# A change to a kernel

A Trainium2 kernel in raw Bass. Each change is traced through the code before it is run; then its result is given, and at the end why.

## The inputs

From the reference program:

~~~python
D_MODEL = 1024
BATCH = 1
SEQ = 256
DEPTH = 2
GRID_W = 64
CTX_LEN = 256
Q_BLOCK = 128
ROPE_BASE = 10000.0
EPS = 1e-6
MLA_HEADS = 8
MLA_NOPE = 64
MLA_ROPE = 32
MLA_QK = MLA_NOPE + MLA_ROPE
MLA_V = 64
MLA_Q_RANK = 384
MLA_KV_RANK = 256
GQA_HEADS = 8
GQA_KV_HEADS = 2
GQA_GROUP = GQA_HEADS // GQA_KV_HEADS
GQA_DIM = 64
FOUR_GROUPS = 4
FOUR_GROUP_DIM = 128
FOUR_WIDTH = FOUR_GROUPS * FOUR_GROUP_DIM
D_FF = 2816
CONV_W = 3
N_BRANCH = 3
KV_COLS = MLA_KV_RANK + MLA_ROPE + 2 * GQA_KV_HEADS * GQA_DIM
Q_COLS = MLA_Q_RANK + GQA_HEADS * GQA_DIM
FOUR_START = KV_COLS + Q_COLS
GATE_START = FOUR_START + FOUR_WIDTH
IN_COLS = GATE_START + N_BRANCH * D_MODEL
A_HEADS = 8
A_HEAD_DIM = 64
A_WIDTH = A_HEADS * A_HEAD_DIM
DILATED_PATTERNS = ((128, 1), (512, 4), (2048, 16))
A_HALF_STEPS = 64
A_BLOCK = 64
REL_BUCKETS = 32
REL_MAX_DISTANCE = 1024
B_HEADS = 4
B_KEY_DIM = 128
B_VAL_DIM = 256
B_K_WIDTH = B_HEADS * B_KEY_DIM
B_V_WIDTH = B_HEADS * B_VAL_DIM
CHUNK = 32
def setup_inputs(seed=0):
    out = dict(first_inputs(seed))
    for name, value in second_inputs(seed + 1).items():
        if name != "x":
            out[name + "_2"] = value
    return out
def setup_inputs(seed=0):
    import zlib
    import numpy as np
    out = dict(_drawn_inputs(seed))
    spreads = {}
    factors = {'ctx': 2.968,
     'b_mod': 3.808,
     'g_norm1': 8.0,
     'g_norm2': 6.056,
     'g_cq': 8.0,
     'g_ckv': 8.0,
     'g_qn_mla': 8.0,
     'g_kn_mla': 8.0,
     'g_qn_gqa': 8.0,
     'g_kn_gqa': 8.0,
     'conv_b': 8.0,
     'gla_gate_up_2': 2.674,
     'gla_gate_bias_2': 7.741,
     'gla_norm_2': 28.764,
     'hgrn_lower_bounds_2': 8.0,
     'hgrn_norm_2': 25.542,
     'rel_bias_2': 8.0}
    for name, (base, spread) in spreads.items():
        noise = np.random.default_rng([zlib.crc32(name.encode()), seed]).standard_normal(out[name].shape)
        drawn = base * np.exp(spread * noise) if base else spread * noise
        out[name] = __import__('jax').numpy.asarray(drawn.astype(out[name].dtype))
    for name, factor in factors.items():
        out[name] = (out[name] * factor).astype(out[name].dtype)
    return out
~~~

## The kernel

This version passes the check below. Parts that the changes do not touch are left out, as marked.

~~~python
from contextlib import ExitStack
import concourse.bass as bass
import numpy as np
from concourse import mybir
F32 = mybir.dt.float32
F32R = mybir.dt.float32r
U32 = mybir.dt.uint32
ALU = mybir.AluOpType
ACT = mybir.ActivationFunctionType
AX = mybir.AxisListType
P = 128
D = 1024
KD = D // P
SEQ = 256
DEPTH = 2
EPS = 1e-6
LN_EPS = 1e-5
HEADS = 8
NOPE, ROPE, MLA_QK, MLA_V = 64, 32, 96, 64
Q_RANK, KV_RANK = 384, 256
GQA_KV, GQA_DIM = 2, 64
AT_CKV, AT_KROPE, AT_KG, AT_VG = 0, 256, 288, 416
AT_CQ, AT_QG, AT_FOUR, AT_GATE = 544, 928, 1440, 1952
KV_COLS = AT_CQ
# ... lines 25 to 30 stand in the diff
MOD_TILES = MOD // P
GRID_W = 64
ROPE_BASE = 10000.0
A_DIM = 64
A_WIDTH = HEADS * A_DIM
B_HEADS, B_KEY, B_VAL = 4, 128, 256
GATE_RANK = 16
MIX = A_WIDTH + B_HEADS * B_VAL
# ... lines 39 to 62 left out
GEMM_BANKS = 4
# ... lines 64 to 75 left out
class Units:
# ... lines 77 to 89 left out
    def reads_now(self, b, back=0):
        n = self.reads[b] - back
        return n if self.loop is None or not self.loop[2][b] else self.loop[0] * self.loop[2][b] + n
# ... lines 93 to 97 left out
    def leave(self, times):
        _, events, per, made, reads = self.loop
# ... lines 100 to 103 left out
class Tally:
    def __init__(self, sem):
        self.sem, self.n, self.loop = sem, 0, None
# ... lines 107 to 114 left out
    def leave(self, times):
        _, per, n = self.loop
# ... lines 117 to 147 left out
def two_block_kernel(nc, a, out):
    ctx = ExitStack()
    with ctx:
        def sb(name, shape, dt=F32):
            return ctx.enter_context(nc.sbuf_tensor(name, shape, dt))
        def sem(name):
            return ctx.enter_context(nc.semaphore(name))
# ... lines 155 to 157 left out
        dft_d = sb("dft_d", [P, 2, P])
# ... lines 159 to 171 left out
        RAW, SPLIT, ACTS, X = (sum(SIZES[:i]) for i in range(4))
# ... lines 173 to 184 left out
        def view(at, *shape):
            return shaped(rows(P, at, int(np.prod(shape))), shape)
        def rounded(name, at, *shape):
            n = int(np.prod(shape))
            assert at + n <= WORK, (at, shape)
            return shaped(nc.alloc_sbuf_tensor_at(name, [P, n], F32R, offset=arena_at + 4 * at)[:, :], shape)
        def parts(name, at, *shape):
            return (rounded(name + "_coarse", at, *shape), rounded(name + "_fine", at + int(np.prod(shape)), *shape))
# ... lines 193 to 217 left out
        proj = view(X + 8192, 4, AT_GATE)
        latkv = view(X + 20096, 2, 512)
        pr, prT = view(X + 18048, 2, 512), view(X + 19072, 2, 512)
        lat_n = view(X + 18048, 2, D)
        o_sb = view(X + 20096, D)
        rope_p = view(X + 19328, 2, HEADS * ROPE)
        squared = [view(X + 21120, 768), view(X + 18816, 512)]
# ... lines 225 to 231 stand in the diff
        sg = view(X + 16384, 3, 512)
        tmp = view(X + 17920, 2, 512)
        y_sum = view(X + 18944, 2, 512)
        mT = view(X, KF, 512)
        mT_parts = (rounded("ffn_mid_coarse", X + KF * 512, KF, 512), rounded("ffn_mid_fine", X, KF, 512))
        conv_a, conv_v = view(X + 2 * KF * 512, 2, 512), view(X + 2 * KF * 512 + 1024, 2, 512)
        gate_b = [view(X + 18432, 2, D), view(X + 2 * KF * 512, 2, D)]
# ... lines 239 to 269 left out
        first_loaded = sem("first_loaded")
        x_loaded, ctx_loaded, loaded = sem("x_loaded"), sem("ctx_loaded"), sem("loaded")
        landed = [sem(f"weights_landed{i}") for i in range(RING)]
        first_landed = [sem(f"first_landed{i}") for i in range(RING, FIRST_MOD)]
        coarse_ready, fine_ready = sem("coarse_ready"), sem("fine_ready")
        gemm_done = sem("gemm_done")
        bank_read = [sem(f"bank_read{i}") for i in range(GEMM_BANKS)]
        dve_done, act_done = sem("dve_done"), sem("act_done")
        banks_cleared = sem("banks_cleared")
        silu_ready, diff_ready, diff_saved = sem("silu_ready"), sem("diff_ready"), sem("diff_saved")
        mid_ready, mid_coarse = sem("mid_ready"), sem("mid_coarse")
        mod_ready, gates_saved, gates_loaded = sem("mod_ready"), sem("gates_saved"), sem("gates_loaded")
        x_done = sem("x_done")
# ... lines 283 to 289 stand in the diff
        scores_done, max_done, exp_done = sem("scores_done"), sem("max_done"), sem("exp_done")
        pT_done, pT_copied, biased = sem("pT_done"), sem("pT_copied"), sem("biased")
        conv_mid, silu_done, m_done = sem("conv_mid"), sem("silu_done"), sem("m_done")
        bias_loaded, up_cleared, up_loaded = sem("bias_loaded"), sem("up_cleared"), sem("up_loaded")
        tri_loaded, ln_loaded, ln_root = sem("tri_loaded"), sem("ln_loaded"), sem("ln_root")
        abs_ready, lng_ready, gate_ready = sem("abs_ready"), sem("lng_ready"), sem("gate_ready")
        d_ready, exps_ready = sem("d_ready"), sem("exps_ready")
        qe_ready, kd_ready, qd_ready = sem("qe_ready"), sem("kd_ready"), sem("qd_ready")
        span2_ready, span3_ready, crossed = sem("span2_ready"), sem("span3_ready"), sem("crossed")
        scan_read, o_sq, y_ready = sem("scan_read"), sem("o_sq"), sem("y_ready")
        f_ready, lb_ready, lb_diff = sem("f_ready"), sem("lb_ready"), sem("lb_diff")
        out_saved = sem("out_saved")
# ... lines 302 to 309 left out
        def _(pe):
# ... lines 311 to 313 left out
            seen = {s: Tally(s) for s in (xn_ready, h_ready, h_even, nrm_ready, gqa_ready, exp_done, pT_copied, biased, m_done,
                                          qe_ready, kd_ready, qd_ready, span2_ready, span3_ready, o_sq, y_ready)}
# ... lines 316 to 320 left out
            def release():
                slot_release.append(("mm", u.made))
            def split_weights(k, n, loads=1):
# ... lines 324 to 326 left out
                slot_release.append(("fine", fine.n))
                return [w[:, p, 0:k * n].rearrange("p (k n) -> p k n", k=k) for w in (w_co, w_fi)]
            def begin():
                b = u.bank()
                if u.loop is not None or u.reads[b] > 1:
                    pe.wait_ge(bank_read[b], u.reads_now(b, 1))
# ... lines 333 to 336 left out
            def evacuated(reads=None):
                for b in range(GEMM_BANKS):
                    if u.reads[b]:
                        pe.wait_ge(bank_read[b], u.reads_now(b) if reads is None else reads[b])
            def seen_next(s, by=1):
                pe.wait_ge(s, seen[s].next(by))
# ... lines 343 to 422 left out
            def first_transposes(pair):
                for b, n in first_copied[2 * pair:2 * pair + 2]:
                    pe.wait_ge(bank_read[b], n)
# ... lines 426 to 432 left out
            def mod_chunk(last=False):
                if mod_copied:
                    pe.wait_ge(bank_read[mod_copied[-1][0]], mod_copied[-1][1])
# ... lines 436 to 440 left out
            def norm(nt, project=False, started=0):
# ... lines 442 to 475 left out
            def mla_transposes(kind, t, src, copied):
                if kind == "k" or t < ROPED_TILES:
                    seen_next(nrm_ready)
                else:
                    for b, n in copied:
                        pe.wait_ge(bank_read[b], n)
# ... lines 482 to 486 left out
            def heads_prep(l):
                tiles = prep_tiles(l)
                def products(kind, t):
# ... lines 490 to 492 left out
                    for half in range(2):
# ... lines 494 to 498 left out
                        copied.append((b, u.reads[b]))
# ... lines 500 to 511 left out
            def attend(l):
# ... lines 513 to 521 left out
                def value(i, kt):
                    br, h = i // 8 % 2, i % 8
                    at = AT_VG + (h // 4) * 64 if br else (AT_CKV if h < 4 else AT_CQ) + (h % 4) * 64
                    return proj[:, kt, at:at + 64]
# ... lines 526 to 530 left out
                heads_loop(16 * items_of(l), score, value, pr, prT, keys_of, exp_done, mod_chunk, MOD_FILLS if l == 0 else (), after)
# ... lines 532 to 570 left out
                end(mm)
            def fourier(l):
                pe.wait_ge(dft_loaded, 16 * (l + 1))
                times = items_of(l) // 2 * FOUR_GROUPS
                copied = []
                for j in range(times + 1):
                    if j < times:
                        s, g = divmod(j, FOUR_GROUPS)
# ... lines 579 to 585 stand in the diff
                    if j >= 1:
                        b, n = copied[j - 1]
# ... lines 588 to 595 stand in the diff
                n = items_of(l) * P
                def gate(pieces):
                    ps = begin()
                    for k, (w, r) in enumerate(pieces):
                        mm = three(ps[:, 0:n], [v[:, r, :] for v in w], [v[:, k, 0:n] for v in hT], k == 0, k == KD - 1)
                        if r == MERGE_ROWS - 1:
                            end(mm)
                    end(mm)
                with pe.Fori(0, KD // 2) as i:
                    enter_loop(i, 12, 14, [3, 4, 3, 4], True)
                    for _ in range(2):
# ... lines 607 to 611 left out
                        for b in range(3):
                            ps = begin()
                            for k in range(4):
                                o, acts = ps[:, 0:n], [v[:, k, 0:n] for v in foT]
# ... lines 616 to 625 left out
            def ffn_up(l):
                n = items_of(l) * P
                def second_normed():
                    seen_next(h_even)
                    seen_next(h_ready)
                def pair(head=False):
                    for first in range(2):
                        w = split_weights(KD, COLS)
                        if head and first == 0 and n > SEQ:
                            accs = [begin() for _ in range(2)]
                            for s in range(n // SEQ):
                                second_normed()
                                for j in range(2):
                                    for k in range(KD):
                                        at = slice(s * SEQ, (s + 1) * SEQ)
# ... lines 641 to 656 left out
            def ffn_down(l):
# ... lines 658 to 660 left out
                with pe.Fori(0, D // WIDE) as i:
                    enter_loop(i, nt, parts_n - 1 + nt, [1] * parts_n, True)
                    k0, accs = 0, []
                    for part, rows in enumerate(DOWN_ROWS):
                        w = split_weights(rows, WIDE)
                        pe.wait_ge(m_done, made + k0 + rows)
                        for t in range(nt):
                            if part == 0:
                                accs.append(begin())
# ... lines 670 to 725 left out
            def scan_scores(d):
# ... lines 727 to 731 left out
                for j, (h, t) in enumerate(tiles):
                    c = h * SEQ + t * P
                    nc.tensor.matmul(ps[:, j * P:(j + 1) * P], e_k[:, c:c + P], e_q[:, c:c + P], start=True, stop=True,
                                     skip_group_check=True)
# ... lines 736 to 757 left out
            def scan_out(V, v, banks, scored):
                evacuated(scored)
                units = GROUP * V // P
                for un in range(units):
# ... lines 762 to 764 left out
                    for t in range(2):
                        for src in range(2):
                            mm = nc.tensor.matmul(ps[:, c0 + t * P:c0 + (t + 1) * P], v[:, src, vcol:vcol + P],
                                                  sT[:, int(src != t), src * GROUP + h, :], start=(src == 0), stop=(src == 1),
                                                  skip_group_check=True)
# ... lines 770 to 874 left out
        def _(act):
# ... lines 876 to 886 left out
            def take():
                b = u.bank()
                act.wait_ge(gemm_done, u.event())
                return b, pb[b]
# ... lines 891 to 894 left out
            def read(ins, b):
                ins.then_inc(bank_read[b], 1)
            def step(ins):
                ins.then_inc(act_done, 1)
                done.next()
            def settle():
                act.wait_ge(act_done, done.now())
            def evacuated():
                for b in range(GEMM_BANKS):
                    if u.reads[b]:
                        act.wait_ge(bank_read[b], u.reads_now(b))
            def seen_next(s, by=1):
                act.wait_ge(s, seen[s].next(by))
# ... lines 908 to 910 left out
            def split(size, loads=1, ahead=0):
# ... lines 912 to 915 left out
                nc.scalar.copy(w_co[:, p, 0:size], raw_w[:, s, 0:size]).then_inc(coarse_ready, 1)
                coarse.next()
            def coarse_of(dst):
                b, ps = take()
                n = dst.shape[1] * dst.shape[2]
                nc.scalar.copy(dst, ps[:, 0:n].rearrange("p (k t) -> p k t", k=dst.shape[1])).then_inc(act_coarse, 1)
# ... lines 922 to 937 left out
            def norm(l, second, nt, updates):
# ... lines 939 to 947 left out
                for t in range(nt):
# ... lines 949 to 960 left out
                    act.wait_ge(bank_read[b], u.reads_now(b))
                    settle()
                    nc.scalar.copy(hT[0][:, 0:4, t * P:(t + 1) * P], affine[:, t % 2, 0:4, :]).then_inc(h_coarse, 1)
# ... lines 964 to 1016 left out
            def gain_columns():
                act.wait_ge(gains_ready, 1)
                for l in range(DEPTH):
# ... lines 1020 to 1026 left out
                    act.wait_ge(bank_read[b], u.reads_now(b))
# ... lines 1028 to 1040 left out
            def heads_prep(l):
                tiles = prep_tiles(l)
                def raw_of(s):
                    kind, t = tiles[s]
                    dst = raw[s % 2]
                    if kind == "q":
                        for half in range(2):
                            b, ps = take()
                            read(nc.scalar.copy(dst[:, half * 384:(half + 1) * 384], ps[:, 0:384]), b)
                            act.wait_ge(bank_read[b], u.reads_now(b))
# ... lines 1051 to 1059 left out
                    kr = proj[:, t, AT_KROPE:AT_KROPE + ROPE].rearrange("p (o d) -> p o d", o=1).to_broadcast([P, HEADS, ROPE])
                    step(nc.scalar.copy(rv[:, :, NOPE:MLA_QK], kr))
                def squares_of(s):
# ... lines 1063 to 1066 left out
                    nc.scalar.activation(squared[1][:, 0:n], proj[:, t, at:at + n], ACT.Square).then_inc(sq_ready, 1)
# ... lines 1068 to 1079 left out
                def turned_mla(kind, t):
                    gain = 2 * int(kind == "k") + int(t < ROPED_TILES)
                    for h0 in range(0, HEADS, 4):
                        dst = kT[:, h0:h0 + 4, t * P:(t + 1) * P] if kind == "k" else qT[t][:, 0, h0:h0 + 4, :]
                        b, ps = take()
                        read(nc.scalar.activation(dst[0:MLA_QK], ps[0:MLA_QK, :].rearrange("p (h t) -> p h t", h=4), ACT.Identity,
                                                  scale=gain_cols[0:MLA_QK, l, gain:gain + 1]), b)
                def turned_gqa(kind, t):
                    def copy(dst, src, rows_of):
                        if t < ROPED_TILES:
                            return nc.scalar.copy(dst, src)
                        gain = 4 + int(kind == "k")
                        return nc.scalar.activation(dst, src, ACT.Identity, scale=gain_cols[rows_of, l, gain:gain + 1])
                    b, ps = take()
                    if kind == "k":
                        read(copy(kT[:, HEADS, t * P:(t + 1) * P], ps[:, 0:P], slice(0, P)), b)
                    else:
                        per = HEADS // GQA_KV
                        for g in range(GQA_KV):
                            rows_of = slice(g * GQA_DIM, (g + 1) * GQA_DIM)
                            m = copy(qT[t][rows_of, 1, g * per:(g + 1) * per, :],
# ... lines 1101 to 1103 left out
                        read(m, b)
# ... lines 1105 to 1115 left out
            def attend(l):
                def after(i):
                    if i % 16 == 15:
                        for half in range(2):
                            coarse_of(oT[0][:, i // 16, 4 * half:4 * half + 4, :])
                heads_loop(16 * items_of(l), pr, prT, lambda i: 512 if i < 32 else 256, None, mod_chunk,
                           MOD_FILLS if l == 0 else (), after, True)
            def heads_loop(heads, p_sb, pT_sb, keys_of, s_in, fill, fills, after, scaled=False):
                made = []
                for i in range(heads + 2):
# ... lines 1126 to 1136 left out
                    if i >= 2:
# ... lines 1138 to 1140 left out
                        if i >= 4:
                            act.wait_ge(gemm_done, made[i - 4])
                        nc.scalar.copy(pT_sb[:, J % 2, 0:nk], pb[6 + J % 2][:, 0:nk]).then_inc(pT_copied, 1)
                    if i in fills:
                        fill()
                    if i >= 2:
                        skip()
                        made.append(u.made)
# ... lines 1149 to 1161 stand in the diff
                with act.Fori(0, KD // 2) as i:
                    u.enter(i, 12, 14)
                    ring.enter(i, [4, 3, 4, 3])
                    coarse.enter(i, 4)
                    for f in range(2):
                        split(SLOT, 4)
                        for br in range(3):
                            if br == 2:
                                u.event()
                                split(SLOT, 3)
                            b, ps = take()
                            b1 = (u.turn - 4) % GEMM_BANKS
                            act.wait_ge(bank_read[b1], u.reads_now(b1))
                            read(nc.scalar.activation(sg[:, br, 0:n], ps[:, 0:n], ACT.Sigmoid), b)
# ... lines 1176 to 1184 left out
            def ffn_up(l):
                ns = items_of(l) // 2
                n = items_of(l) * P
                def middle(acc, j, c):
                    b, ps = take()
# ... lines 1190 to 1192 left out
                    return b, u.reads_now(b)
                def pair(f, used):
# ... lines 1195 to 1198 left out
                    for j, (b, v) in enumerate(taps):
                        act.wait_ge(bank_read[b], v)
# ... lines 1201 to 1240 left out
            [ring.next() for _ in range(RING)]
# ... lines 1242 to 1246 left out
            for l in range(DEPTH):
                norm(l, 0, 4, updates)
# ... lines 1249 to 1301 left out
            def scan_norm(banks, scale, bufs=norm_bufs[0]):
                osb, osq, _ = bufs
# ... lines 1304 to 1347 left out
            def log_gate_step(c):
                for d in range(2):
# ... lines 1350 to 1355 left out
                    elif c == 2:
                        settle()
                        nc.scalar.activation(z, z, ACT.Ln, bias=1.0).then_inc(abs_ready, 1)
# ... lines 1359 to 1449 left out
                    features_out(ACT.Sigmoid, input_half(g + 2, C_K))
                    features(ACT.Sigmoid, input_half(g + 2, C_K + 1))
                    log_gates(g + 2)
            out_tail(None)
        @block.vector
        def _(dve):
            u = Units()
            done = Tally(dve_done)
# ... lines 1458 to 1464 stand in the diff
                dve.wait_ge(gemm_done, u.event())
                return b, pb[b]
            def skip(n=1):
                for _ in range(n):
                    u.bank()
                    u.event()
            def read(ins, b):
                ins.then_inc(bank_read[b], 1)
            def step(ins):
                ins.then_inc(dve_done, 1)
                done.next()
            def settle():
                dve.wait_ge(dve_done, done.now())
            def link(ins):
                step(ins)
                settle()
            def evacuated():
                for b in range(GEMM_BANKS):
                    if u.reads[b]:
                        dve.wait_ge(bank_read[b], u.reads_now(b))
            def seen_next(s, by=1):
                dve.wait_ge(s, seen[s].next(by))
            def copy_out(dst, m=P, n=512):
                b, ps = take()
                read(nc.vector.tensor_copy(dst, ps[0:m, 0:n]), b)
            def fine(size):
# ... lines 1491 to 1493 left out
                nc.vector.tensor_tensor(w_fi[:, p, 0:size], raw_w[:, s, 0:size], w_co[:, p, 0:size].bitcast(F32),
                                        ALU.subtract).then_inc(fine_ready, 1)
            def fine_of(acts, k0, k, t0, t):
                b, ps = take()
                seen_next(act_coarse)
                read(nc.vector.tensor_tensor(acts[1][:, k0:k0 + k, t0:t0 + t],
                                             ps[:, 0:k * t].rearrange("p (k t) -> p k t", k=k),
                                             acts[0][:, k0:k0 + k, t0:t0 + t].bitcast(F32), ALU.subtract), b)
            def split_here(parts, src):
                link(nc.vector.tensor_copy(parts[0], src))
                return nc.vector.tensor_tensor(parts[1], src, parts[0].bitcast(F32), ALU.subtract)
            def later():
                b = u.bank()
                return b, u.event(), u.reads_now(b)
# ... lines 1508 to 1510 left out
            def mod_out(unit, l, c, n):
                b, ps = made(unit)
                at = slice(2 * c, 2 * (c + n))
# ... lines 1514 to 1516 left out
                link(nc.vector.tensor_reduce(mod_t[:, l, at, :], strips, AX.X, ALU.add))
                read(nc.vector.tensor_tensor(mod_t[:, l, at, :], mod_t[:, l, at, :], bias, ALU.add), b)
# ... lines 1519 to 1523 left out
            def mod_chunk(units=None, last=False):
                units = units or mod_units(last)
                if filled[0] > FIRST_MOD:
                    mod_out(units[0], *divmod(filled[0] - 1, MOD_CHUNKS), 1)
                if not last:
# ... lines 1529 to 1531 left out
                    read(nc.vector.tensor_copy(mod_row, ps[0:MOD_ROWS, 0:COLS]), b)
            def gains(l, second):
                sec, g = (4, T_G2) if second else (1, T_G1)
                gain = cols[:, 2 * l, g:g + KD].rearrange("p (k s) -> p k s", s=1).to_broadcast([P, KD, 2])
                return nc.vector.scalar_tensor_tensor(out=mod_gain[:, l, second, :, :], in0=mod_t[:, l, sec * KD:(sec + 1) * KD, :],
                                                      scalar=1.0, in1=gain, op0=ALU.add, op1=ALU.mult)
            def xn_of(t):
                nc.vector.tensor_scalar(xn[:, t % 2, :], x_tok[:, t, :], small[:, 8 + t:9 + t], None, ALU.mult).then_inc(xn_ready, 1)
            def norm_begin(t0, t1):
                seen_next(roots_ready)
                link(nc.vector.reciprocal(small[:, 8 + t0:8 + t1], small[:, 4 + t0:4 + t1]))
            def norm(l, second, nt, first=None, started=0):
# ... lines 1544 to 1558 left out
            def norm_out(l, t, second, used, unit=None):
# ... lines 1560 to 1576 left out
                dve.wait_ge(bank_read[b], reads)
                settle()
                at = slice(t * P, (t + 1) * P)
                if second and t % 2 == 0:
                    nc.vector.tensor_copy(hT[0][:, 4:8, at], affine[:, t % 2, 4:8, :]).then_inc(h_half, 1)
# ... lines 1582 to 1585 left out
                nc.vector.tensor_tensor(hT[1][:, :, at], affine[:, t % 2, :, :], hT[0][:, :, at].bitcast(F32),
                                        ALU.subtract).then_inc(h_ready, 1)
# ... lines 1588 to 1620 left out
            def latents(l):
                full = items_of(l)
                used = []
                def turned(t):
# ... lines 1625 to 1643 left out
            def heads_prep(l):
# ... lines 1645 to 1668 left out
                def rotate_gqa(s):
# ... lines 1670 to 1682 left out
                    step(nc.vector.tensor_tensor(ov[:, 0], av[:, 0], bv[:, 1], ALU.subtract))
                    return nc.vector.tensor_tensor(ov[:, 1], av[:, 1], bv[:, 0], ALU.add)
# ... lines 1685 to 1691 left out
                for s, (kind, t) in enumerate(tiles):
# ... lines 1693 to 1713 left out
                    elif kind == "q":
                        src = proj[:, t, AT_QG:AT_QG + HEADS * GQA_DIM]
# ... lines 1716 to 1720 left out
                    else:
                        link(nc.vector.reciprocal(small[:, 64:74], small[:, 16:26]))
# ... lines 1723 to 1725 left out
                        src = keys if roped else proj[:, t, AT_KG:AT_KG + GQA_KV * GQA_DIM].rearrange("p (h d) -> p h d", h=GQA_KV)
# ... lines 1727 to 1731 left out
            def attend(l):
                def after(i):
                    if i % 16 == 15:
                        for half in range(2):
                            fine_of([v[:, i // 16] for v in oT], 4 * half, 4, 0, P)
                heads_loop(16 * items_of(l), lambda i: 512 if i < 32 else 256, lambda i: o_sb[:, i % 16 * 64:i % 16 * 64 + 64], None,
                           mod_chunk, MOD_FILLS if l == 0 else (), after, True)
            def heads_loop(heads, keys_of, dst, bias, fill, fills, after, scaled=False):
                for i in range(heads + 3):
                    if i < heads:
# ... lines 1742 to 1745 left out
                        if bias is not None:
                            if i >= 2:
                                dve.wait_ge(exp_done, J - 2)
                            nc.vector.scalar_tensor_tensor(out=s_sb[:, J % 2, :], in0=src, scalar=A_DIM ** -0.5, in1=bias(i),
                                                           op0=ALU.mult, op1=ALU.add).then_inc(biased, 1)
# ... lines 1751 to 1754 left out
                        if scaled:
                            link(largest)
# ... lines 1757 to 1759 left out
                    if i >= 3:
                        b, ps = take()
                        J = n_max[0] - 3 if i < heads else n_max[0] - (heads + 2 - i)
                        link(nc.vector.reciprocal(small[:, 84 + J % 4:85 + J % 4], small[:, 52 + J % 4:53 + J % 4]))
                        read(nc.vector.tensor_scalar(dst(i - 3), ps[:, 0:64],
                                                     small[:, 84 + J % 4:85 + J % 4], None, ALU.mult), b)
                        after(i - 3)
                    if i in fills:
                        fill()
            def fourier(l):
                times = items_of(l) // 2 * FOUR_GROUPS
                for j in range(times + 1):
                    if j < times:
# ... lines 1773 to 1779 stand in the diff
                    u.enter(i, 12, 14)
                    done.enter(i, 6)
                    coarse.enter(i, 4)
                    for f in range(2):
                        fine(SLOT)
                        sigmoids = []
                        for br in range(3):
                            b = u.bank()
                            u.event()
                            sigmoids.append((b, u.reads_now(b)))
# ... lines 1790 to 1792 left out
                        for br in range(3):
                            b, ps = take()
                            dve.wait_ge(bank_read[sigmoids[br][0]], sigmoids[br][1])
                            dst = tmp[:, br - 1, 0:n] if br else y
                            read(nc.vector.tensor_tensor(dst, sg[:, br, 0:n], ps[:, 0:n], ALU.mult), b)
                            dve.wait_ge(bank_read[b], u.reads_now(b))
                            if br:
                                link(nc.vector.tensor_tensor(y, y, dst, ALU.add))
                        split_here([v[:, bass.ds(i * 2 + f, 1), 0:n] for v in yT],
# ... lines 1802 to 1805 left out
            def add_to_x(use, t, c, s, b, ps, k):
                gates, pieces = gate_b[use], piece[use]
                read(nc.vector.tensor_tensor(pieces[:, k % 2, :], ps[:, 0:WIDE], gates[:, s, bass.ds(c, WIDE)], ALU.mult), b)
                dve.wait_ge(bank_read[b], u.reads_now(b))
                xs = x_tok[:, t, bass.ds(c, WIDE)]
                nc.vector.tensor_tensor(xs, xs, pieces[:, k % 2, :], ALU.add).then_inc(x_done, 1)
                n_x[0] += 1
            def mix_out(l):
                for c in range(D // WIDE):
# ... lines 1815 to 1819 left out
                    for t in range(items_of(l)):
                        b, ps = take()
# ... lines 1822 to 1826 left out
            def ffn_up(l):
                ns = items_of(l) // 2
                n = items_of(l) * P
                def taps(f, acc, j):
                    b, ps = take()
# ... lines 1832 to 1834 left out
                    link(nc.vector.scalar_tensor_tensor(out=a_s[:, :, 1:SEQ], in0=u_s[:, :, 0:SEQ - 1],
                                                        scalar=cols[:, 2 * l, bass.ds(f + T_TAP0, 1)],
                                                        in1=a_s[:, :, 1:SEQ], op0=ALU.mult, op1=ALU.add))
                    read(nc.vector.scalar_tensor_tensor(out=a_s[:, :, 0:SEQ - 1], in0=u_s[:, :, 1:SEQ],
                                                        scalar=cols[:, 2 * l + 1, bass.ds(f + T_TAP2, 1)],
                                                        in1=a_s[:, :, 0:SEQ - 1], op0=ALU.mult, op1=ALU.add), b)
                    return b
                def pair(f):
# ... lines 1843 to 1846 left out
                    for j in range(2):
                        b = taps(f + j + KF, conv_v, j)
                        dve.wait_ge(bank_read[b], u.reads_now(b))
# ... lines 1850 to 1907 left out
            dve.wait_ge(bank_read[b], u.reads_now(b))
# ... lines 1909 to 1920 left out
            dve.wait_ge(bank_read[(u.turn - 1) % GEMM_BANKS], u.reads_now((u.turn - 1) % GEMM_BANKS))
# ... lines 1922 to 1960 left out
            def decays(d, g):
# ... lines 1962 to 1970 left out
                nc.vector.tensor_tensor(lv, rv[:, :, end:end + 1].to_broadcast(shape), rv, ALU.subtract).then_inc(d_ready, 1)
                nc.vector.tensor_tensor(mv, rv, rv[:, :, ref:ref + 1].to_broadcast(shape), ALU.subtract).then_inc(d_ready, 1)
# ... lines 1973 to 1980 left out
                nc.vector.tensor_tensor(far[:, :, 0:8:7], far[:, :, 1:7:5], total[:, :, 1:7:5], ALU.add).then_inc(d_ready, 1)
            def factors(d, scan, q, k):
                run, mid, last, inv, span2, span3 = decay[d]
                dve.wait_ge(exps_ready, 5 * scan + 4)
                nc.vector.tensor_tensor(last, last, k, ALU.mult).then_inc(kd_ready, 1)
# ... lines 1986 to 1988 left out
                nc.vector.tensor_tensor(run, run, q, ALU.mult).then_inc(qd_ready, 1)
# ... lines 1990 to 2007 left out
            def scan_scores(d):
                b, ps = take()
                if masked:
                    dve.wait_ge(bank_read[masked[-1][0]], masked[-1][1])
# ... lines 2012 to 2019 left out
            def norm_roots(root, bufs=norm_bufs[0]):
                dve.wait_ge(bank_read[root[0]], root[1])
                link(nc.vector.reciprocal(bufs[2], bufs[2]))
            def scan_norm(V, f0, gain0, gates, bufs=norm_bufs[0]):
                osb, _, rsd = bufs
# ... lines 2025 to 2048 left out
            def out_tail(l, norm, rest, following):
# ... lines 2050 to 2060 left out
                for t in range(2):
# ... lines 2062 to 2064 left out
                    dve.wait_ge(bank_read[b], u.reads_now(b))
# ... lines 2066 to 2078 left out
                    for at in halves:
                        xs = x_tok[:, t, at]
                        nc.vector.scalar_tensor_tensor(out=xs, in0=xs, scalar=small[:, 82 + t:83 + t], in1=lnb[:, 1, at],
                                                       op0=ALU.mult, op1=ALU.add).then_inc(x_done, 1)
# ... lines 2083 to 2095 left out
            def ab_fill():
                chunk()
                if ab_filled[0] == 3:
                    for d in range(2):
                        seen_next(abs_ready)
                        z = gate_ab[:, d, :, :]
                        nc.vector.scalar_tensor_tensor(out=z, in0=z, scalar=0.0, in1=zt[:, d, :].rearrange("p (h t) -> p h t", h=B_HEADS),
                                                       op0=ALU.min, op1=ALU.subtract).then_inc(lng_ready, 1)
                ab_filled[0] += 1
            def turned_out(i):
# ... lines 2106 to 2110 left out
                dve.wait_ge(bank_read[b], u.reads_now(b))
                split_here([v[:, 0:4, at] for v in y2T], ya).then_inc(y_ready, 1)
# ... lines 2113 to 2154 left out
            nc.vector.tensor_tensor(lbv[:, 0, :], cols[:, 4, T_LB + C_HEADS:T_LB + 2 * C_HEADS], cols[:, 4, T_LB:T_LB + C_HEADS],
                                    ALU.subtract).then_inc(lb_diff, 1)
# ... lines 2157 to 2159 left out
            def forget(g):
                c = c_in[g % 2]
                evacuated()
                for d in range(2):
# ... lines 2164 to 2168 left out
                    nc.vector.tensor_scalar(c[:, C_K + d, :], c[:, C_G + d, :], -1.0, 1.0, ALU.mult, ALU.add).then_inc(f_ready, 1)
# ... lines 2170 to 2222 left out
        def _(pool):
# ... lines 2224 to 2253 left out
            def even_fine(l):
                before, made = 4 + 8 * l, 2 * l
                for j in range(items_of(l) // 2):
                    t = 2 * j
                    at = slice(t * P, (t + 1) * P)
                    pool.wait_ge(h_coarse, before + t + 1)
                    pool.wait_ge(h_half, made + j + 1)
                    nc.gpsimd.tensor_tensor(hT[1][:, :, at], affine[:, 0, :, :], hT[0][:, :, at].bitcast(F32),
                                            ALU.subtract).then_inc(h_even, 1)
            updates = 0
            heads = 0
            for l in range(DEPTH):
# ... lines 2266 to 2292 left out
                pool.dma_start(dft_l, a["c_dft_l"].rearrange("(t p) n -> p t n", p=P)).then_inc(dft_loaded, 16)
# ... lines 2294 to 2312 left out
                def fine(f):
                    nc.gpsimd.tensor_tensor(mid(mT_parts[1], f), mid(mT, f), mid(mT_parts[0], f).bitcast(F32),
                                            ALU.subtract).then_inc(m_done, 1)
# ... lines 2316 to 2342 left out
        def _(sp):
# ... lines 2344 to 2383 left out
            for l in range(DEPTH):
# ... lines 2385 to 2409 left out
                rows = np.cumsum((0,) + DOWN_ROWS).tolist()
# ... lines 2411 to 2431 left out
            for t in range(2):
                for half in range(2):
                    sp.wait_ge(x_done, X_UPDATES + 4 + 2 * t + half + 1)
                    at = slice(half * WIDE, (half + 1) * WIDE)
                    sp.dma_start(out[0, t * P:(t + 1) * P, at], x_tok[:, t, at]).then_inc(out_saved, 16)
            sp.wait_ge(out_saved, 64)
def constants():
    f = np.float32
# ... lines 2440 to 2446 stand in the diff
    def rope(width):
        nf = width // 4
        inv = (f(ROPE_BASE) ** (-np.arange(nf, dtype=f) / f(nf))).astype(f)
        ang = np.concatenate([(tok // GRID_W).astype(f)[:, None] * inv, (tok % GRID_W).astype(f)[:, None] * inv], 1)
        return np.concatenate([np.cos(ang), np.sin(ang)], 1)
    dist = SEQ - 1 - np.arange(DIFFS)
    half, exact = BUCKETS // 2, BUCKETS // 4
    n = np.abs(dist)
    large = exact + (np.log(np.maximum(n, 1) / exact) / np.log(1024 / exact) * (half - exact)).astype(np.int32)
    bucket = np.where(dist > 0, half, 0) + np.where(n < exact, n, np.minimum(large, half - 1))
    onehot = (bucket[None, :] == np.arange(BUCKETS)[:, None])
    count = (n <= 64).astype(int) + (n % 4 == 0) * (n // 4 <= 64) + (n % 16 == 0) * (n // 16 <= 64)
    lncount = np.where(count > 0, np.log(np.maximum(count, 1)), MASKED)
    tri = np.concatenate([lane[:, None] <= lane[None, :], lane[:, None] > lane[None, :]], 1)
    return {
        "c_ident": np.eye(P, dtype=f), "c_dft_l": dft_l.astype(f), "c_dft_d": dft_d.astype(f),
        "c_rope_m": rope(ROPE).astype(f), "c_rope_g": rope(GQA_DIM).astype(f),
        "c_onehot": onehot.astype(f), "c_lncount": np.repeat(lncount[None].astype(f), HEADS, 0),
        "c_tri": tri.astype(np.uint32),
    }
GATE_LOADS = []
for _l in range(DEPTH):
    for _use in range(2):
        GATE_LOADS.append((GATE_LOADS[-1] if GATE_LOADS else 0) + items_of(_l) // 2)
# ... lines 2471 to 2476 left out
def kernel(**inputs):
# ... lines 2478 to 2481 left out
    given = {name: np.ascontiguousarray(inputs[name]) for name in _INS}
# ... lines 2483 to 2489 left out
~~~

## The check

Each version is built for the chip and then run in the instruction-level simulator with its race detector on. The run must end, and the outputs must be finite and agree with the reference within bounds. A version can fail by a data race, a semaphore race, a deadlock, NaN or inf, wrong values, a read of memory that it has not written, or a refusal by the build. The simulator fills memory that was never written with NaN and refuses most reads of bytes that still belong to an earlier tile.

## Change 1, to the kernel above

~~~diff
--- before.py
+++ after.py
@@ -25,6 +25,7 @@
 AT_TAIL = 1792
 LATENTS_DONE = 768 + 512
 FOUR_GROUPS = 4
+WAVES = SEQ // 2 + 1
 D_FF = 2816
 KF = D_FF // P
 MOD = 6 * D
@@ -225,7 +226,8 @@
         turned_gqa_in = view(X + 21888, 512)
         raw = [view(X + 22400, 768), view(X + 18048, 768)]
         rope_t = view(X + 23168, 2, 512)
-        dft_l = view(X + 16000, 2, 512)
+        dft_l = view(X + 16000, 2, 2 * WAVES)
+        waves, odd_waves = view(X + 19072, 2, SEQ), view(X + 19584, 2, WAVES)
         gate_rows = rows(2 * KD, X + 17024, 512)
         foT = parts("fourier_out", X + 20096, 4, 512)
         yT = parts("merged", X + 8192, KD, 512)
@@ -283,7 +285,7 @@
         zeros_ready, gains_ready, tables_ready, gqa_ready = sem("zeros_ready"), sem("gains_ready"), sem("tables_ready"), sem("gqa_ready")
         roots_ready, xn_ready = sem("roots_ready"), sem("xn_ready")
         h_coarse, h_ready, act_coarse = sem("h_coarse"), sem("h_ready"), sem("act_coarse")
-        h_half, h_even = sem("h_half"), sem("h_even")
+        h_half, h_even, odd_ready = sem("h_half"), sem("h_even"), sem("odd_ready")
         ukv_loaded, uq_loaded, dft_loaded = sem("ukv_loaded"), sem("uq_loaded"), sem("dft_loaded")
         raw_ready, sq_ready, ssh_ready = sem("raw_ready"), sem("sq_ready"), sem("ssh_ready")
         rsh_ready, nrm_ready = sem("rsh_ready"), sem("nrm_ready")
@@ -579,7 +581,7 @@
                         ps = begin()
                         b = (u.turn - 1) % GEMM_BANKS
                         for i in range(2):
-                            mm = nc.tensor.matmul(ps[:, :], proj[:, 2 * s + i, AT_FOUR + g * P:AT_FOUR + (g + 1) * P],
+                            mm = nc.tensor.matmul(ps[:, 0:2 * WAVES], proj[:, 2 * s + i, AT_FOUR + g * P:AT_FOUR + (g + 1) * P],
                                                   dft_l[:, i, :], start=(i == 0), stop=(i == 1))
                         end(mm)
                         copied.append((b, u.reads[b]))
@@ -588,8 +590,9 @@
                         pe.wait_ge(bank_read[b], n)
                         ps = begin()
                         for i in range(2):
-                            mm = nc.tensor.matmul(ps[:, 0:SEQ], dft_d[:, i, :], pr[:, (j - 1) % 2, i * SEQ:(i + 1) * SEQ],
-                                                  start=(i == 0), stop=(i == 1))
+                            at = slice(i * WAVES, (i + 1) * WAVES)
+                            mm = nc.tensor.matmul(ps[:, at], dft_d[:, i, :], pr[:, (j - 1) % 2, at], start=True, stop=True,
+                                                  skip_group_check=True)
                         end(mm)
             def merge(l):
                 evacuated()
@@ -1149,13 +1152,18 @@
                         after(i - 2)
             def fourier(l):
                 times = items_of(l) // 2 * FOUR_GROUPS
+                turned = []
                 for j in range(times + 1):
                     if j < times:
                         b, ps = take()
-                        read(nc.scalar.copy(pr[:, j % 2, :], ps[:, :]), b)
+                        read(nc.scalar.copy(pr[:, j % 2, 0:2 * WAVES], ps[:, 0:2 * WAVES]), b)
                     if j >= 1:
-                        s, g = divmod(j - 1, FOUR_GROUPS)
-                        coarse_of(foT[0][:, g:g + 1, s * SEQ:(s + 1) * SEQ])
+                        b, ps = take()
+                        if j >= 3:
+                            b0, n0 = turned[j - 3]
+                            act.wait_ge(bank_read[b0], n0)
+                        turned.append((b, u.reads_now(b)))
+                        nc.scalar.copy(odd_waves[:, (j - 1) % 2, :], ps[:, WAVES:2 * WAVES]).then_inc(odd_ready, 1)
             def merge(l):
                 n = items_of(l) * P
                 act.wait_ge(gates_saved, 16)
@@ -1458,7 +1466,7 @@
             coarse = Tally(coarse_ready)
             slots = [0]
             seen = {s: Tally(s) for s in (roots_ready, sq_ready, rsh_ready, scores_done, exp_done, silu_done, conv_mid,
-                                          h_coarse, h_even, act_coarse, abs_ready, kd_ready, qd_ready)}
+                                          h_coarse, h_even, odd_ready, act_coarse, abs_ready, kd_ready, qd_ready)}
             n_x, n_max, n_bias = [0], [0], [0]
             def take():
                 b = u.bank()
@@ -1773,7 +1781,13 @@
                         skip()
                     if j >= 1:
                         s, g = divmod(j - 1, FOUR_GROUPS)
-                        fine_of(foT, g, 1, s * SEQ, SEQ)
+                        b, ps = take()
+                        y = waves[:, (j - 1) % 2, :]
+                        even, odd = ps[:, 0:WAVES], odd_waves[:, (j - 1) % 2, :]
+                        seen_next(odd_ready)
+                        step(nc.vector.tensor_tensor(y[:, 0:WAVES], even, odd, ALU.add))
+                        link(nc.vector.tensor_tensor(y[:, WAVES:SEQ], even[:, WAVES - 2:0:-1], odd[:, WAVES - 2:0:-1], ALU.subtract))
+                        read(split_here([v[:, g, s * SEQ:(s + 1) * SEQ] for v in foT], y), b)
             def merge(l):
                 n = items_of(l) * P
                 with dve.Fori(0, KD // 2) as i:
@@ -2440,7 +2454,7 @@
     tok = np.arange(SEQ)
     ang = 2 * np.pi * np.outer(tok, tok) / SEQ
     norm = 1.0 / np.sqrt(SEQ * P)
-    dft_l = np.concatenate([np.cos(ang), np.sin(ang)], 1) * norm
+    dft_l = np.concatenate([np.cos(ang)[:, 0:WAVES], np.sin(ang)[:, 0:WAVES]], 1) * norm
     lane = np.arange(P)
     ang = 2 * np.pi * np.outer(lane, lane) / P
     dft_d = np.concatenate([np.cos(ang), -np.sin(ang)], 1)
~~~

### Trace

1. The hunks in order:
 - `WAVES = SEQ // 2 + 1` is 129.
 - `dft_l` becomes `[P, 2, 258]`. `waves` is new at X+19072 (512 words) and `odd_waves` at X+19584 (258 words).
 - Semaphore `odd_ready` is added.
 - PE: the first product is 258 columns wide; the second becomes two separate products into columns 0:129 and 129:258.
 - ACT: the copy into `pr` is 258 wide, and `coarse_of` gives way to a copy into `odd_waves`.
 - DVE: `odd_ready` joins `seen`, and `fine_of` gives way to add, subtract and `split_here`.
 - `constants()`: `dft_l` keeps 129 cosine and 129 sine columns.

2. The arithmetic. Previously, output column n was D0ᵀ·C[n] + D1ᵀ·S[n], where C and S came from the cosine and sine columns. With SEQ = 256, cos at 256−k equals cos at k, and sin changes sign. So y[k] = even+odd for k = 0..128, and y[256−k] = even−odd.
 The slice `WAVES - 2:0:-1` runs 127, 126, ..., 1, which is 127 elements. The destination `y[:, WAVES:SEQ]` is 129..255, also 127. Column 129 receives k = 127 (256−127 = 129), and column 255 receives k = 1. The minus already sits in `-np.sin(ang)` of `dft_d`, so `even` and `odd` are the two unsummed terms. Values agree.

3. Do the table shapes agree? The constant is now [256, 258]; the load rearranges it as `"(t p) n -> p t n"`, giving [128, 2, 258], the shape of `dft_l`. It occupies X+16000..16516, a subset of the former 16000..17024, so it meets no new neighbour. How the DRAM tensor's shape is declared is in omitted lines.

4. PSUM on PE. The first product writes 258 fp32 words, 1032 bytes, inside one 2 KiB bank. The second pair uses columns 0:129 and 129:258, both `start=True, stop=True`. Does the second start destroy the first result? The Trainium skill's PSUM page says `first_mm` clears bits over the bank but not data, and that groups on disjoint columns that do not accumulate are harmless. Neither product accumulates, so both halves survive. The start at word 129 is 4-byte aligned. `end(mm)` hangs on the later matmul; the PSUM page says matmuls complete in program order, so that event covers both. Columns 258..511 are never read.

5. `pr`. ACT writes `pr[:, j % 2, 0:258]` and PE reads slices 0:129 and 129:258, all written. PE waits `bank_read[b]` to `n` before the read. Could ACT at j = 2 overwrite `pr[:, 0]` while product 0 still reads it? ACT's `take()` waits for the first product of j = 2; PE issues that after the second product handled at j = 1. The completion order closes it.

6. Two engines on one bank. ACT reads `ps[:, WAVES:2 * WAVES]` and DVE reads `ps[:, 0:WAVES]` of the same bank. The PSUM page warns that ScalarE and VectorE reads of one bank and quadrant collide even on disjoint columns. DVE runs `seen_next(odd_ready)` before its first PSUM read, and ACT's copy carries `.then_inc(odd_ready, 1)`, which fires at completion. At the first unit DVE waits for 1, at the second 2, at the eighth (l = 0, `times` = 8 if four items) 8; ACT increments once per unit. The tally continues across layers. No overlap, and `odd_ready` has a single producer and a single waiter.

7. Reuse of `odd_waves`. The list `turned` has j−1 entries before the append at trip j. At j = 1 and 2 buffers 0 and 1 are fresh. At j = 3 buffer 0 is rewritten, after `turned[0]`, the unit of j = 1, which used buffer 0. At j = 8 the entry is `turned[5]`, the unit of j = 6, with (6−1)%2 = 1 = (8−1)%2.
 Is the count right? `n0` is `reads_now(b)` after ACT's own `take()`, thus includes that unit; DVE's final `read(...)` supplies that increment, after its add and subtract were settled. ACT does not also increment it, so each bank use still has one increment. PE's `begin()` waits for the previous use, which keeps ACT's and DVE's increments in sequence.

8. Can this circle? ACT at trip j needs DVE's unit j−2; DVE needs `odd_ready` for j−2, given two trips earlier. ACT first drains the first product of j, then that unit. Nothing DVE needs for j−2 lies behind the wait. `act_coarse` loses one increment and one `seen_next` per unit together; other users of it in omitted lines cannot be judged.

9. DVE chain. The add is a `step`, the subtract a `link`, whose `settle` waits `done.now()`, covering both writes of `y`. `split_here` links the coarse copy, then subtracts with `bank_read` attached. So at that increment coarse and fine are both landed, and PE's `evacuated()` at `merge` covers `foT[0]`, formerly written by ACT. Reuse of `waves` two trips later comes behind the settled instructions of the intervening trip. Shapes: `y` and `v[:, g, 256 columns]` are both [P, 256].

10. Is each operand legal? Add and subtract take one PSUM input (`even`) and one SBUF input (`odd`), so the two-PSUM rule is respected. All start at partition 0. The inputs step by −1 in the free dimension; the SBUF page reports VectorE reads with a backward step (of one row) working, and the VectorE page names steps of ±1. How the slice helper lowers a negative step is not printed; it stays a small doubt. `tensor_copy` into the rounded type already occurs in `split_here` for `yT`.

11. Aliases. X+19072..19842 lies in `prT` (19072..20096), `lat_n`, `squared[1]`, `rope_p` and `y_sum` (18944..19968). The `prT` reads by PE in `attend` finish before the first fourier event that ACT or DVE waits for. ACT's own `prT` writes reach DVE through PE the same way. `y_sum` in `merge` is written behind a `take()` whose matmuls follow `evacuated()`, hence after the last use of `waves`. `foT` starts at 20096, above 19842. `gate_b[0]` also covers it, but overlaps `y_sum` and `foT` already, so its load must come after them. DVE now writes `foT[0]` over `o_sb`; PE's reads of `o_sb` precede the fourier products.

12. Weighing. No fault followed from the printed lines. The riskiest new access is the DVE read of a bank that ACT also reads, closed by `seen_next(odd_ready)`; the `odd_waves` rewrite is closed by `act.wait_ge(bank_read[b0], n0)`. Residual doubt lies with the negative-step slice and the unprinted constant declaration. The forecast is a run that ends with agreeing outputs.

Verdict before the run: it passes the check (chance of passing: 86 in 100).

### Result

The version passed the check. It also gave the right result on a Trainium2 chip.

## Why change 1 passed

A near version failed with a data race:

~~~text
RaceCondition: Single-core race (core 0)
WRITE(region3) without proper synchronization with prior op READ(region3) which is DVE instruction #574, but this WRITE is only synchronized with DVE instructions through #573.
Prior Instruction I-13126 : DVE TensorTensor wait:S[odd_ready]>=6 out=[dt.float32@region3_set+19328:[[24576, 128], [1, 129]]] in=[dt.float32@bank3_set:[[512, 128], [1, 129]], dt.float32@region3_set+19713:[[24576, 128], [1, 129]]] op=AluOpType.add  update:S[dve_done]++1
Current Instruction I-10028 : ACT TensorCopy wait:S[gemm_done]>=270 out=[dt.float32@region3_set+19713:[[24576, 128], [1, 129]]] in=[dt.float32@bank2_set+129:[[512, 128], [1, 129]]]  update:S[odd_ready]++1
~~~

From that version to this one:

~~~diff
--- before.py
+++ after.py
@@ -1153,4 +1153,5 @@
             def fourier(l):
                 times = items_of(l) // 2 * FOUR_GROUPS
+                turned = []
                 for j in range(times + 1):
                     if j < times:
@@ -1158,5 +1159,9 @@
                         read(nc.scalar.copy(pr[:, j % 2, 0:2 * WAVES], ps[:, 0:2 * WAVES]), b)
                     if j >= 1:
-                        _, ps = take()
+                        b, ps = take()
+                        if j >= 3:
+                            b0, n0 = turned[j - 3]
+                            act.wait_ge(bank_read[b0], n0)
+                        turned.append((b, u.reads_now(b)))
                         nc.scalar.copy(odd_waves[:, (j - 1) % 2, :], ps[:, WAVES:2 * WAVES]).then_inc(odd_ready, 1)
             def merge(l):
~~~

The fragile place is `odd_waves`: two buffers that ACT rewrites while DVE's add and subtract may still read them. `odd_ready` orders only the write before the read. The rule, from the code and the message, is that such a rewrite needs a wait that covers the old reader, direct or inherited through another engine.

In the near version the four-bank rotation supplied that on most trips. Number the products of a layer from 0: trip j's second product is 2j, so trips 3 to 7 reuse the bank of trip j−2's second product. There PE's `pe.wait_ge(bank_read[b], u.reads_now(b, 1))` awaits DVE's `read(split_here(...))`, and ACT inherits this through `gemm_done`.

With `times` 8, the last trip has no first product, so its second product is number 15, whose bank last held number 11, a product ACT itself read. Trip 6's was number 12. Nothing then tells ACT that DVE has finished trip 6.

The message shows this: I-13126 waits `odd_ready` for 6 and reads region3_set+19713 and bank3; I-10028 writes that address and reads bank2. The offset 129 is buffer 1.

The added `act.wait_ge(bank_read[b0], n0)` takes `turned[5]` at j = 8, trip 6's product. DVE increments that `bank_read` after the add and subtract that read `odd_waves`.

The trace in hindsight. The forecast was right. Step 7 decided it: at j = 8 "the entry is `turned[5]`, the unit of j = 6", the pair of the near version's message. It did not note that the bank rotation already covers trips 3 to 7.

Step 11 is false that 19072..19842 "lies in" `squared[1]` and `rope_p`: `squared[1]` ends at 19328 and `rope_p` covers 19328..19840, so each only overlaps it.

The pass and the chip result settle the negative-step slice of step 10 and the table shape of step 3 for this kernel. Step 11's claim that `gate_b[0]`'s load "must come after them" was a guess over left-out lines; step 8 set the other `act_coarse` users aside as left out.

To carry over. When a new two-slot buffer passes data from one engine to another, check the last trip of the loop separately: a trip that skips one product shifts the bank rotation, and an ordering that bank reuse gave on the other trips can vanish there.
